# Two mixer layers (convolution with LRU, two attentions) with feed-forward layers

A Trainium2 kernel in Tile, and a series of changes to it. Each change is traced through the code, then its result is given.

`build` collects a list of `steps`, each with weight units and a function, and a final loop emits them in order. For every unit that does not reuse an earlier one a DMA on `nc.sync` fills an `"st"` tile, and unless the unit is `"raw"`, `split` makes a high part on ScalarE and a low part on VectorE or GpSimd, so that `mm3` forms a product from three matmuls into PSUM (tag `"mm"` with 3 slots, `"ax"` with 5). Nearly all [128, 512] activations share tag `"a"` with 67 slots. Side work waits in the deque `bg`, which `runbg` empties by a credit of microseconds, or in `deferred`, whose entries are numbered in weight-bearing steps. Tile derives every semaphore from the order in which the code reads and writes each tile.

## The inputs

The reference program's inputs, by name, type and shape:

~~~text
x: float32 [1, 512, 1024]
norm1_g: float32 [1, 1024]
w_in: float32 [1, 1024, 6656]
b_in: float32 [1, 6656]
conv_dw_w: float32 [1, 31, 1024]
conv_dw_b: float32 [1, 1024]
conv_ln_g: float32 [1, 1024]
conv_ln_b: float32 [1, 1024]
conv_w_out: float32 [1, 1024, 1024]
conv_b_out: float32 [1, 1024]
lru_conv_w: float32 [1, 4, 1280]
lru_conv_b: float32 [1, 1280]
lru_wa: float32 [1, 16, 80, 80]
lru_ba: float32 [1, 1280]
lru_wx: float32 [1, 16, 80, 80]
lru_bx: float32 [1, 1280]
lru_lambda: float32 [1, 1280]
lru_w_out: float32 [1, 1280, 1024]
w_mix_out: float32 [1, 1024, 1024]
norm2_g: float32 [1, 1024]
ffn_w1: float32 [1, 1024, 2816]
ffn_w3: float32 [1, 1024, 2816]
ffn_w2: float32 [1, 2816, 1024]
norm_f_g: float32 [1024]
c_2: float32 [1, 1024]
w_ada_2: float32 [1, 1024, 9216]
b_ada_2: float32 [1, 9216]
g_pre_2: float32 [1, 3, 1024]
g_post_2: float32 [1, 3, 1024]
w_gu1_2: float32 [1, 1024, 5632]
w_dn1_2: float32 [1, 2816, 1024]
w_gu2_2: float32 [1, 1024, 5632]
w_dn2_2: float32 [1, 2816, 1024]
w_in_2: float32 [1, 1024, 8224]
w_a2_2: float32 [1, 16, 512]
b_a_2: float32 [1, 512]
b_f_2: float32 [1, 16]
g_gla_2: float32 [1, 1024]
w_pa_2: float32 [1, 1024, 1024]
w_pb_2: float32 [1, 1024, 1024]
w_out_2: float32 [1, 1024, 1024]
~~~

## The kernel

This version passes the check below. Parts that the changes do not touch are left out, as marked.

~~~python
from collections import deque
from contextlib import ExitStack
import numpy as np
import concourse.bass as bass
import concourse.tile as tile
from concourse import mybir
from concourse.masks import make_identity
F32 = mybir.dt.float32
F32R = mybir.dt.float32r
BF16 = mybir.dt.bfloat16
U8 = mybir.dt.uint8
I32 = mybir.dt.int32
AF = mybir.ActivationFunctionType
ALU = mybir.AluOpType
AX = mybir.AxisListType
P = 128
T = 512
D = 1024
KT = D // P
NFF = 2816 // P
NRNN = 1280 // P
EPS = 1e-6
FULL = (0, T)
HALVES = ((0, T // 2), (T // 2, T))
_COLS = [
    ("norm1_g", 8), ("b_in", 52), ("conv_dw_w", 8 * 31), ("conv_dw_b", 8), ("conv_ln_g", 8),
    ("conv_ln_b", 8), ("conv_b_out", 8), ("lru_conv_w", 10 * 4), ("lru_conv_b", 10), ("lru_ba", 10),
    ("lru_bx", 10), ("lru_lambda", 10), ("norm2_g", 8), ("norm_f_g", 8), ("b_ada_2", 72),
    ("g_pre_2", 24), ("g_post_2", 24), ("b_a_2", 4), ("g_gla_2", 8), ("b_f_2", 1),
]
COL = {}
# ... lines 32 to 35 left out
NCOL = _n
def lru_rows(m, k):
    return {m: (0, 0, 0), m - 1: (1, 0, 64), m + 1: (1, 64, 0)}[k]
def build(tc, I, O, dbg=None):
    nc = tc.nc
    ctx = ExitStack()
    PS = bass.MemoryType.PSUM
    cp = ctx.enter_context(tc.tile_pool(name="cp", bufs=1))
    wp = ctx.enter_context(tc.tile_pool(name="wp", bufs=1))
    sp = ctx.enter_context(tc.tile_pool(name="sp", bufs=1))
    ap = ctx.enter_context(tc.tile_pool(name="ap", bufs=1))
    pp = ctx.enter_context(tc.tile_pool(name="pp", bufs=1, space=PS))
    NA = 67
    NST, NHI, NLO = 5, 5, 5
    LA_D, LA_P = 4, 3
    NKEEP = {"w_mix_out": 3, "w_out": 3, "ffn_w2": 2}
    uid = [0]
    def nm(s):
        uid[0] += 1
        return f"{s}_{uid[0]}"
    def at(dt=F32, n="a"):
        return ap.tile([P, T], dt, tag="a", bufs=NA, name=nm(n))
    def small(w=4, n="s", dt=F32):
        return sp.tile([P, 8], dt, tag="s", bufs=24, name=nm(n))[:, :w]
    def pmm():
        return pp.tile([P, T], F32, tag="mm", bufs=3, name=nm("mm"))
    def pax():
        return pp.tile([P, T], F32, tag="ax", bufs=5, name=nm("ax"))
    act = nc.scalar.activation
    V = nc.vector
    G = nc.gpsimd
    mm = nc.tensor.matmul
    pcol = cp.tile([P, NCOL], F32, name="pcol")
    nc.gpsimd.dma_start(pcol, I["pcol"])
    def col(name, j=0, w=1):
        c = COL[name] + j
        return pcol[:, c:c + w]
    ident = cp.tile([P, P], F32, name="ident")
    make_identity(nc, ident)
    ones = cp.tile([P, P], F32, name="ones")
    G.memset(ones, 1.0)
    steps = []
    def add(units, fn, own=0.0, frac=1.0):
        us = sum(u[2] * u[3] / P * (0.647 * frac - 0.143) for u in units if u[0] == "w")
        steps.append((units, fn, us - own))
    def wunits(name, m, ktiles, cut):
        out, k = [], 0
        for c in cut:
            out.append(("w", I[name][m][:, k:k + c, :], c, P, (name, m, k)))
            k += c
        assert k == ktiles
        return out
    def split(src, hi, lo, eng=None):
        act(hi, src, AF.Copy)
        (eng or V).tensor_tensor(lo, src, hi, ALU.subtract)
    def mm3(out, whi, wlo, xh, xl, start, stop):
        mm(out, whi, xh, start=start, stop=False)
        mm(out, whi, xl, start=False, stop=False)
        mm(out, wlo, xh, start=False, stop=stop)
    def gemm(out, W, rhs, r=FULL, k0=0, K=None, M=P):
        K = len(rhs) if K is None else K
        k = k0
        for hi, lo, kc in W:
            for c in range(kc):
                h, l = rhs[k]
                mm3(out, hi[c][:, :M], lo[c][:, :M], h[:, r[0]:r[1]], l[:, r[0]:r[1]], k == 0, k == K - 1)
                k += 1
    bg = deque()
    credit = [0.0]
    NEXT = object()
    def later(us, fn):
        bg.append((us, fn))
    def runbg(us):
        credit[0] = min(credit[0] + us, 8.0)
        while bg and (bg[0] is NEXT or credit[0] >= 0.5 * bg[0][0]):
            it = bg.popleft()
            if it is NEXT:
                break
            credit[0] -= it[0]
            it[1]()
        if not bg:
            credit[0] = min(credit[0], 0.0)
    def flush(W=None):
        while bg:
            it = bg.popleft()
            if it is not NEXT:
                it[1]()
        credit[0] = 0.0
    deferred, now = [], [0]
    def defer(n, fn):
        deferred.append((now[0] + n, fn))
# ... lines 127 to 147 left out
    def bcast(y, nt):
        return bcast2(diag(y, nt), nt)
# ... lines 150 to 154 left out
    def bcast2(dg, nt):
        R = pax()
        mm(R[:, :nt * P], ones, dg.rearrange("p n t -> p (n t)"), start=True, stop=True)
        return R[:, :nt * P]
    def rms_diag(acc, r, scale=1.0 / D):
        nt = (r[1] - r[0]) // P
        pc = pax()
        rstat(pc, [acc], r)
        a = small(nt)
        V.tensor_scalar(a, pc[:, :nt], scale, EPS, ALU.mult, ALU.add)
        return diag(rsqrt(a, nt), nt)
    def rms_rows(acc, r, scale=1.0 / D):
        return bcast2(rms_diag(acc, r, scale), (r[1] - r[0]) // P)
    def sumsq(acc, src, r, first, scale=1.0, eng=None):
        eng = eng or V
        if first:
            act(acc[:, r[0]:r[1]], src, AF.Square, scale=scale)
        else:
            t = at(n="sq")
            act(t[:, r[0]:r[1]], src, AF.Square, scale=scale)
            eng.tensor_tensor(acc[:, r[0]:r[1]], acc[:, r[0]:r[1]], t[:, r[0]:r[1]], ALU.add)
    def pairs(n):
        return [(at(F32R, "hi"), at(F32R, "lo")) for _ in range(n)]
    def rs(t, r):
        return t[:, r[0]:r[1]]
    dcol = {}
    def derive(name, w, fn):
        t = cp.tile([P, w], F32, name="d_" + name)
# ... lines 183 to 185 left out
    def half(src, w):
        return lambda t: V.tensor_scalar(t, col(src, 0, w), 0.5, None, ALU.mult)
# ... lines 188 to 191 left out
    def mk_decay(t):
        lam = col("lru_lambda", 0, 10)
        e, w, w2, s = (cp.tile([P, 10], F32, name=nm("lam")) for _ in range(4))
# ... lines 195 to 211 left out
    mods = cp.tile([P, 72], F32, name="mods")
    crow = cp.tile([P, D], F32, name="crow")
    gp = cp.tile([P, 24], F32, name="gp")
    gq = cp.tile([P, 24], F32, name="gq")
    gfp = cp.tile([P, 8], F32, name="gfp")
# ... lines 217 to 222 left out
        def fn(W):
            w = W[0][:, 0]
            if n == 0:
                ada["c"] = crow
                nc.gpsimd.dma_start(crow, I["c_2"].partition_broadcast(P))
                act(crow, crow, AF.Silu)
            V.scalar_tensor_tensor(w, w, 1.0, crow, ALU.mult, ALU.mult, accum_out=mods[:, n:n + 1])
        add([("raw", I["w_ada"][n], 1, D)], fn, own=1.2)
    X = [at(n=f"x{m}") for m in range(KT)]
    for m in range(KT):
        nc.sync.dma_start(X[m], I["x"][m])
    H = {}
    def start_norm(W):
        acc = at(n="acc")
        for m in range(KT):
            sumsq(acc, X[m], FULL, m == 0)
        R = rms_rows(acc, FULL)
        H["h"] = pairs(KT)
        for m in range(KT):
            t = at(n="ht")
            V.scalar_tensor_tensor(t, X[m], col("norm1_g", m), R, ALU.mult, ALU.mult)
            split(t, *H["h"][m])
    add([], start_norm)
    def delay(acc, u, d, w, b, first=False):
        if d == 0:
            V.tensor_scalar(acc, u, w, b, ALU.mult, ALU.add)
        elif first:
            V.memset(acc[:, 0:d], 0.0)
            V.tensor_scalar(acc[:, d:], u[:, :T - d], w, None, ALU.mult)
        else:
            V.scalar_tensor_tensor(acc[:, d:], u[:, :T - d], w, acc[:, d:], ALU.mult, ALU.add)
    CV = [None] * KT
    def glu_step(m):
        st = {}
        def fa(W):
            pa = pmm()
            gemm(pa, W, H["h"])
            st["a"] = at(n="ga")
            act(st["a"], pa, AF.Identity, bias=col("b_in", m))
        def fg(W):
            pg = pmm()
# ... lines 264 to 268 left out
            def taps(d0, d1):
                def f():
                    if d0 == 0:
                        cv["p"] = [pax(), pax()]
                    for d in range(d0, d1):
                        w = dcol["hdw"][:, m * 31 + 30 - d:m * 31 + 31 - d]
                        acc = cv["p"][d % 2]
                        delay(acc, u, d, w, col("conv_dw_b", m), first=d < 2)
                return f
# ... lines 278 to 293 left out
    XB = [None] * NRNN
    XBP = [None] * NRNN
    XBN = [None] * NRNN
    def rx_step(j):
        def fn(W):
            pz = pmm()
            gemm(pz, W, H["h"])
            z, xb = at(n="rx"), at(n="xb")
            act(z, pz, AF.Identity, bias=col("b_in", 16 + j))
            for d in range(4):
                delay(xb, z, d, col("lru_conv_w", j * 4 + 3 - d), col("lru_conv_b", j))
            XB[j] = xb
            def parts():
                XBP[j] = (at(F32R, "xbh"), at(F32R, "xbl"))
                split(xb, *XBP[j])
            def sides(m):
                XBN[m] = (at(F32R, "xnh"), at(F32R, "xnl"))
                for q in range(2):
                    for k in (m - 1, m + 1):
                        if m // 5 == k // 5:
                            _, to, fr = lru_rows(m % 5, k % 5)
                            act(XBN[m][q][to:to + 64], XBP[k][q][fr:fr + 64], AF.Copy)
            defer(2, parts)
            for m in (j - 1, j) if j % 5 == 4 else (j - 1,) if j % 5 else ():
                defer(3, lambda m=m: sides(m))
        add(wunits("w_in", 16 + j, KT, [8]), fn, own=2.7)
    GT = {}
    def gate_step(g, m):
        j = g * 5 + m
        side = slice(64 if m == 0 else 0, 64 if m == 4 else P)
        def fn(W):
            (hi, lo, kc), = W
            for q, nmq in ((0, "hba"), (1, "hbx")):
                pg = pmm()
                mm3(pg, hi[2 * q], lo[2 * q], *XBP[j], True, False)
                xh, xl = (t[side] for t in XBN[j])
                mm3(pg, hi[2 * q + 1][side], lo[2 * q + 1][side], xh, xl, False, True)
                th = at(n="gt")
                act(th, pg, AF.Tanh, bias=dcol[nmq][:, j:j + 1], scale=0.5)
                GT[q, j] = th
            r, ith = GT[0, j], GT[1, j]
            tt = at(n="tt")
            act(tt, r, AF.Tanh, bias=pdec[:, j:j + 1], scale=pdec[:, j:j + 1])
            act(r, r, AF.Exp, bias=ndec[:, j:j + 1], scale=ndec[:, j:j + 1])
            a2 = at(n="a2")
            act(a2, r, AF.Square)
            V.scalar_tensor_tensor(tt, a2, 1.0, tt, ALU.add, ALU.mult)
            V.scalar_tensor_tensor(XB[j], ith, 1.0, XB[j], ALU.add, ALU.mult)
            GT[2, j] = tt
        add([("w", I["lru_w"][j], 4, P)], fn, own=1.2)
    def scan_step(g):
        def fn(W):
            for m in range(5):
                j = g * 5 + m
                act(GT[2, j], GT[2, j], AF.Sqrt, scale=0.25)
            for m in range(5):
                j = g * 5 + m
                V.tensor_tensor(XB[j], XB[j], GT[2, j], ALU.mult)
                V.tensor_tensor_scan(XB[j], GT[0, j], XB[j], 0.0, ALU.mult, ALU.add)
        add([], fn, own=6.0)
    HB = [None] * NRNN
    def rg_step(j):
        def fn(W):
            pz = pmm()
            gemm(pz, W, H["h"])
            ge = at(n="ge")
            act(ge, pz, AF.Gelu_apprx_tanh, bias=col("b_in", 26 + j))
            V.tensor_tensor(ge, ge, XB[j], ALU.mult)
            HB[j] = (at(F32R, "hbh"), at(F32R, "hbl"))
            split(ge, *HB[j])
        add(wunits("w_in", 26 + j, KT, [8]), fn, own=1.2)
    pool_steps = [len(steps) + 4, 0]
    for it in "g0 r0 r1 r2 g1 r3 r4 g2 a0 r5 a1 g3 a2 r6 a3 r7 a4 r8 r9 s0 g4 b0 g5 b1 g6 b2 g7 b3 q0 b4 q1 q2 s1 q3 q4 q5 q6 q7 q8 q9".split():
        n = int(it[1])
        {"g": glu_step, "r": rx_step, "q": rg_step, "s": scan_step, "a": lambda m: gate_step(0, m),
         "b": lambda m: gate_step(1, m)}[it[0]](n)
    YB = [None] * KT
    def yb_step(m):
        st = {}
        def fz(W):
            pz = pmm()
            gemm(pz, W, H["h"])
# ... lines 376 to 388 left out
    def ln_mean():
        pc = pax()
        rstat(pc, [H["cs"]], FULL)
        y = small(4)
        V.tensor_scalar(y, pc[:, :4], 1.0 / D, None, ALU.mult)
        H["mean"] = bcast(y, 4)
        H["lnv"] = at(n="lnv")
    def ln_var(m):
        V.tensor_tensor(CV[m], CV[m], H["mean"], ALU.subtract)
        sumsq(H["lnv"], CV[m], FULL, m == 0)
    def ln_rstd():
        H["lnr"] = rms_rows(H["lnv"], FULL)
# ... lines 401 to 418 left out
        def fn(W):
            pz = pmm()
            gemm(pz, W, H["h"])
            TA[m] = at(n="tha")
            act(TA[m], pz, AF.Tanh, bias=dcol["hb_in"][:, 36 + m:37 + m], scale=0.5)
        add(wunits("w_in", 36 + m, KT, [8]), fn)
    def ya_step(m):
        def fn(W):
            py = pmm()
            gemm(py, W, U2)
            y = at(n="ya")
            act(y, py, AF.Identity, bias=col("conv_b_out", m))
            V.scalar_tensor_tensor(y, TA[m], 1.0, y, ALU.add, ALU.mult)
            V.tensor_tensor(y, y, YB[m], ALU.add)
            hi, lo = at(F32R, "m1h"), at(F32R, "m1l")
            act(hi, y, AF.Copy, scale=0.5)
            V.scalar_tensor_tensor(lo, y, 0.5, hi, ALU.mult, ALU.subtract)
            M1.append((hi, lo))
# ... lines 437 to 443 left out
    for m in range(KT):
        ya_step(m)
    def frac(r):
        return (r[1] - r[0]) / T
    def product(name, src, cuts, done, ms, r, own, back=False, between=None):
        st = {}
        K = sum(cuts)
        todo = []
        k0 = 0
        for c in cuts:
            todo += [(m, k0, c) for m in ms]
            k0 += c
        if back:
            todo.reverse()
        count = {m: 0 for m in ms}
        for m, k0, c in todo:
            count[m] += 1
            n = count[m]
            def fn(W, m=m, k0=k0, c=c, n=n):
                if n == 1:
                    st[m] = pmm()
                (hi, lo, _), = W
                for k in range(c):
                    h, l = src[k0 + k]
                    mm3(rs(st[m], r), hi[k], lo[k], rs(h, r), rs(l, r), n == 1 and k == 0,
                        n == len(cuts) and k == c - 1)
                if n == len(cuts):
                    done(rs(st[m], r), m, r)
            add([("w", I[name][m][:, k0:k0 + c, :], c, P, (name, m, k0))], fn, frac=frac(r),
                own=own if n == len(cuts) else 0.0)
            if between:
                between()
    def boundary(name, src, cuts, done, nfull, epi, first_half=None, between=None):
        for m in range(nfull):
            product(name, src, cuts, done, [m], FULL, 0.6, between=between)
        last = list(range(nfull, KT))
        product(name, src, cuts, done, last, HALVES[0], 0.34)
        add([], lambda W: bg.extend(epi(HALVES[0])))
        product(name, src, cuts, done, last, HALVES[1], 0.34, back=True)
        add([], flush)
        add([], lambda W: bg.extend(epi(HALVES[1])))
        if first_half:
            first_half(HALVES[0])
        add([], flush)
    def acc_sumsq(key, src, m, r, scale=1.0):
        if key not in H:
            H[key] = at(n="acc")
            H[key, "seen"] = set()
        seen = H[key, "seen"]
        first = all(t not in seen for t in range(r[0], r[1], T // 2))
        seen.update(range(r[0], r[1], T // 2))
        sumsq(H[key], src, r, first, scale=scale)
    def mix_done(ps, m, r):
        V.tensor_tensor(rs(X[m], r), rs(X[m], r), ps, ALU.add)
        acc_sumsq("acc", rs(X[m], r), m, r)
    def normed(r, R, pre):
        def grp(m0):
            def f():
                ts = []
                for m in range(m0, m0 + 4):
                    t = at(n="ht")
                    pre(m, rs(t, r), R[0])
                    ts.append(t)
                for m in range(m0, m0 + 4):
                    post_split(m, rs(ts[m - m0], r), r)
            return f
        return [(3.3, grp(0)), (3.3, grp(4))]
    SH = [None]
    def post_split(m, t, r):
        h, l = H["h"][m]
        h, l = rs(h, r), rs(l, r)
        if SH[0] is None:
            split(t, h, l)
        else:
            sh = SH[0](m)
            act(h, t, AF.Identity, bias=sh)
            V.scalar_tensor_tensor(l, t, sh, h, ALU.add, ALU.subtract)
    def n2_half(r):
        R = [None]
        def f0():
            if r[0] == 0:
                H["h"] = M1
            R[0] = rms_rows(H["acc"], r)
        def pre(m, t, R):
            V.scalar_tensor_tensor(t, rs(X[m], r), col("norm2_g", m), R, ALU.mult, ALU.mult)
# ... lines 529 to 534 left out
    NH = 6
    NF = 4
# ... lines 537 to 564 left out
        def f(r):
            for j in range(NH):
                ffn_pair(u, PF, j, r) if r[0] == 0 else ffn_pair(u, PF, NH - 1 - j, r, True)
        return f
    def ffn_rest(u, PF, between=None):
        ffn_first(u, PF)(HALVES[1])
        for j in range(NH, NFF):
            ffn_pair(u, PF, j, FULL, between=between)
# ... lines 573 to 592 left out
    def ffn1_done(ps, m, r):
        V.tensor_tensor(rs(X[m], r), rs(X[m], r), ps, ALU.add)
        acc_sumsq("acc", rs(X[m], r), m, r)
        acc_sumsq("acc2", rs(X[m], r), m, r, scale=col("norm_f_g", m))
# ... lines 597 to 614 left out
        def pre(m, t, R):
            V.scalar_tensor_tensor(t, rs(X[m], r), gfp[:, m:m + 1], R, ALU.mult, ALU.mult)
# ... lines 617 to 636 left out
    def post_half(i, src, last=False):
        def epi(r):
            Y = H["Y"]
            Ry, R = [None], [None]
            nt = (r[1] - r[0]) // P
            def f0():
                Ry[0] = rms_diag(H["accy"], r)
            def upd(m0):
                def f():
                    for m in range(m0, m0 + 2):
                        y, x = rs(Y[m], r), rs(X[m], r)
                        V.tensor_tensor(y, y, Ry[0], ALU.mult)
                        V.tensor_tensor(x, x, y, ALU.add)
                        if last:
                            nc.sync.dma_start(O["out"][m][:, r[0]:r[1]], x)
                        else:
                            acc_sumsq("accx", x, m, r)
                return f
            def f2():
                if r[0] == 0:
                    H["h"] = src[:KT]
                    SH[0] = lambda m: mods[:, 24 * (i + 1) + m:24 * (i + 1) + m + 1]
                R[0] = rms_diag(H["accx"], r)
            def f1():
                Ry[0] = bcast2(Ry[0], nt)
            def f3():
                R[0] = bcast2(R[0], nt)
            def pre(m, t, R):
                V.scalar_tensor_tensor(t, rs(X[m], r), gp[:, 8 * (i + 1) + m:8 * (i + 1) + m + 1], R,
                                       ALU.mult, ALU.mult)
            def end():
                if r[1] == T:
                    del H["accy"], H["Y"]
                    H.pop("accx", None)
            out = [(1.3, f0), (0.0, f1)] + [(1.5, upd(m)) for m in range(0, KT, 2)]
            if not last:
                out += [(1.3, f2), (0.0, f3)] + normed(r, R, pre)
            return out + [(0.0, end)]
        return epi
    ffn_rest(u2, PF2)
    HK, HV, HD = 128, 256, 64
    reset = cp.tile([P, T], U8, name="reset")
# ... lines 679 to 681 left out
    LEVELS = [64, 32, 16, 8, 4, 2, 1]
    lmask = cp.tile([P, 7, P], U8, name="lmask")
    maskb = cp.tile([P, P], BF16, name="maskb")
    identb = cp.tile([P, P], BF16, name="identb")
    def mk_masks(W):
# ... lines 687 to 691 left out
        V.tensor_copy(maskb, t[:, :P])
        for l, m in enumerate(LEVELS[1:]):
            q = at(n="mk")[:, :P]
            G.memset(q, 1.0)
# ... lines 696 to 698 left out
                            channel_multiplier=1)
            G.affine_select(qv, qv, pattern=[[2 * m, n], [0, 2 * m]], compare_op=ALU.is_ge, fill=0.0, base=m - 1,
                            channel_multiplier=-1)
            G.affine_select(qv, qv, pattern=[[0, n], [1, 2 * m]], compare_op=ALU.is_ge, fill=0.0, base=-m,
                            channel_multiplier=0)
            V.tensor_copy(lmask[:, l], q)
        V.tensor_copy(lmask[:, 6], ident)
    add([], mk_masks)
    Q, K_, LA, S = [None] * 4, [None] * 4, [None] * 4, {}
    VA, VB, OA, RW = [[], []], [[], []], [], {}
    QH, KH, PR, PTT, OB = {}, {}, {}, {}, [None] * KT
    def small_half(r):
        def fn(W):
            ps = pmm()
            gemm(ps[0:48, r[0]:r[1]], W, H["h"], r, M=48)
            if "al" not in S:
                S["al"], S["fz"] = at(n="al"), at(n="fz")
            act(S["al"][0:16, r[0]:r[1]], ps[0:16, r[0]:r[1]], AF.Copy)
            act(S["fz"][32:48, r[0]:r[1]], ps[32:48, r[0]:r[1]], AF.Identity, bias=col("b_f_2")[32:48])
        add([("w", I["w2sm"], 8, 48, "w2sm")], fn, frac=frac(r) * 2.6)
    def fox_row(h):
        for t, F in zip(KH[h], S["F"]):
            G.dma_start(t[HD:HD + 1], F[32 + h:33 + h])
    def fox_qk(h2, isq, r=FULL, row=True):
        def fn(W):
            ps = pmm()
            gemm(rs(ps, r), W, H["h"], r)
            for e in range(2):
                h = 2 * h2 + e
                L = QH if isq else KH
                if h not in L:
                    L[h] = (at(F32R, "qh" if isq else "kh"), at(F32R, "ql" if isq else "kl"))
                    if isq:
                        G.memset(L[h][0][HD:HD + 1].bitcast(F32), 1.0)
                hi, lo = (t[0:HD, r[0]:r[1]] for t in L[h])
                pe = ps[e * HD:(e + 1) * HD, r[0]:r[1]]
                if isq:
                    act(hi, pe, AF.Copy, scale=HD ** -0.5)
                    V.scalar_tensor_tensor(lo, pe, HD ** -0.5, hi, ALU.mult, ALU.subtract)
                else:
                    split(pe, hi, lo)
                if not isq and row:
                    fox_row(h)
        add(wunits("w2fm", (16 if isq else 24) + h2, KT, [8]), fn, frac=frac(r), own=1.2 * frac(r))
    NPRE, NQA = 1, 3
    def mix_first(r):
        todo = [lambda: small_half(r)]
        for j in range(NQA):
            for isq in (True, False):
                todo.append(lambda j=j, isq=isq: qa_step(j, isq, r))
        for j in range(NPRE):
            for isq in (True, False):
                todo.append(lambda j=j, isq=isq: fox_qk(j, isq, r, False))
        for f in todo if r[0] == 0 else todo[::-1]:
            f()
    def qa_step(j, isq, r=FULL):
        def fn(W):
            ps = pmm()
            gemm(rs(ps, r), W, H["h"], r)
            L = Q if isq else K_
            if L[j] is None:
                L[j] = at(n="qk")
            act(rs(L[j], r), rs(ps, r), AF.Copy, scale=HK ** -0.5 if isq else 1.0)
        add(wunits("w2fm", j if isq else 4 + j, KT, [8]), fn, frac=frac(r))
    boundary("w_dn1", PF2, CUT22, lambda *a: y_done(0, *a), NF, post_half(0, PF2), mix_first)
    mix_first(HALVES[1])
    xd = ctx.enter_context(tc.tile_pool(name="xd", bufs=1, space=bass.MemoryType.DRAM)).tile([KT, P, T], F32, name="xd")
    def x_out(W):
        for m in range(KT):
            nc.sync.dma_start(xd[m], X[m])
            X[m] = None
    def x_in(W):
        for m in range(KT):
            X[m] = at(n="x")
            nc.sync.dma_start(X[m], xd[m])
# ... lines 774 to 784 left out
    def forget(W):
# ... lines 786 to 788 left out
        F = at(n="F")
# ... lines 790 to 809 left out
    VST = {}
    def v_steps(g, dst, k0=0, k1=4):
        st = VST.setdefault(g, {})
        for kp in range(k0, k1):
            def fn(W, kp=kp):
                if kp == 0:
                    st["ps"] = [pax() for _ in range(4)]
                (hi, lo, kc), = W
                for c in range(2):
                    k = 2 * kp + c
                    h, l = H["h"][k]
                    for t in range(4):
                        sl = slice(t * P, (t + 1) * P)
                        o = st["ps"][t]
                        mm(o, h[:, sl], hi[c], start=k == 0, stop=False)
                        mm(o, l[:, sl], hi[c], start=False, stop=False)
                        mm(o, h[:, sl], lo[c], start=False, stop=k == 7)
                if kp == 3:
                    for t in range(4):
                        dst.append((at(F32R, "vh"), at(F32R, "vl")))
                        split(st["ps"][t], *dst[t])
            add([("w", I["w2v"][g, kp], 2, T)], fn, own=2.4 if kp == 3 else 0.0)
    def r_step(j):
        def fn(W):
            ps = pmm()
            gemm(ps, W, H["h"])
            w = at(n="rw")
            act(w, ps, AF.Tanh, scale=0.5)
            V.scalar_tensor_tensor(w, w, 1.0, ps, ALU.add, ALU.mult)
            RW[j] = w
        add(wunits("w2fm", 8 + j, KT, [8]), fn, own=0.6)
    ITAU = 1.0 / 16.0
    def gla_level(h, l):
        def f():
            m = LEVELS[l]
            b, q, k = LA[h], Q[h], K_[h]
            n = T // (2 * m)
            v = lambda t: t.rearrange("p (n c) -> p n c", c=2 * m)
            if l == 0:
                S["A", h] = at(n="A")
                G.memset(S["A", h], 0.0)
            E = at(n="E")
            bv, ev = v(b), v(E)
            ref = bv[:, :, m - 1:m].to_broadcast([P, n, m])
            V.tensor_tensor(ev[:, :, :m], ref, bv[:, :, :m], ALU.subtract)
            V.tensor_tensor(ev[:, :, m:], bv[:, :, m:], ref, ALU.subtract)
            act(E, E, AF.Exp, scale=ITAU)
            V.tensor_tensor(ev[:, :, :m], ev[:, :, :m], v(k)[:, :, :m], ALU.mult)
            V.tensor_tensor(ev[:, :, m:], ev[:, :, m:], v(q)[:, :, m:], ALU.mult)
            ps = pax()
            for j in range(4):
                sl = slice(j * P, (j + 1) * P)
                mm(ps[:, sl], E[:, sl], E[:, sl], start=True, stop=True)
            A3, p3 = (t.rearrange("p (n t) -> p n t", t=P) for t in (S["A", h], ps))
            if m == 64:
                V.tensor_copy(A3[0:64, :, 64:], p3[0:64, :, 64:])
            else:
                V.copy_predicated(A3, lmask[:, l - 1].unsqueeze(1).to_broadcast([P, 4, P]), p3)
        return f
    def gla_diag(h):
        def f():
            ps = pax()
            for j in range(4):
                sl = slice(j * P, (j + 1) * P)
                mm(ps[:, sl], K_[h][:, sl], Q[h][:, sl], start=True, stop=True)
            A3, p3 = (t.rearrange("p (n t) -> p n t", t=P) for t in (S["A", h], ps))
            V.copy_predicated(A3, lmask[:, 6].unsqueeze(1).to_broadcast([P, 4, P]), p3)
        return f
    def gla_off(h):
        def f():
            b, q, k = LA[h], Q[h], K_[h]
            blk = lambda t, j, n=1: t[:, j * P:(j + n) * P]
            tot = small(4)
            V.tensor_scalar(tot, b.rearrange("p (n t) -> p n t", t=P)[:, :, P - 1], ITAU, None, ALU.mult)
            et = small(4)
            act(et, tot, AF.Exp)
            eq, ek = at(n="eq"), at(n="ek")
            act(blk(eq, 1, 2), blk(b, 1, 2), AF.Exp, scale=ITAU)
            act(blk(eq, 0), blk(b, 3), AF.Exp, scale=ITAU)
            V.tensor_tensor(blk(eq, 1, 2), blk(eq, 1, 2), blk(q, 1, 2), ALU.mult)
            V.tensor_tensor(blk(eq, 0), blk(eq, 0), blk(q, 3), ALU.mult)
            V.tensor_scalar(blk(eq, 3), blk(eq, 0), et[:, 2:3], None, ALU.mult)
            for j in range(3):
                act(blk(ek, j), blk(b, j), AF.Exp, scale=-ITAU, bias=tot[:, j:j + 1])
            V.tensor_tensor(blk(ek, 0, 3), blk(ek, 0, 3), blk(k, 0, 3), ALU.mult)
            V.tensor_scalar(blk(ek, 3), blk(ek, 0), et[:, 1:2], None, ALU.mult)
            p0, p1 = pax(), pax()
            mm(p0[:, 0:P], blk(ek, 0), blk(eq, 1), start=True, stop=True)
            mm(p0[:, P:3 * P], blk(ek, 3), blk(eq, 2, 2), start=True, stop=True)
            mm(p1[:, 0:2 * P], blk(ek, 1), blk(eq, 2, 2), start=True, stop=True)
            mm(p1[:, 2 * P:3 * P], blk(ek, 2), blk(eq, 0), start=True, stop=True)
            A = S.pop(("A", h))
            hl = [(at(F32R, "Ah"), at(F32R, "Al")) for _ in range(3)]
            dst = [(0, 0), (1, 0), (2, 0), (2, 2)]
            for j, (i, o) in enumerate(dst):
                split(blk(A, j), blk(hl[i][0], o), blk(hl[i][1], o))
            for i, o, n, src in ((0, 1, 3, p0[:, 0:3 * P]), (1, 1, 2, p1[:, 0:2 * P]), (2, 1, 1, p1[:, 2 * P:3 * P])):
                split(src, blk(hl[i][0], o, n), blk(hl[i][1], o, n))
            S["AT", h] = [tuple(blk(hl[i][q], o, 4 - j) for q in (0, 1)) for j, (i, o) in enumerate(dst)]
        return f
    def gla_out(h):
        def f():
            AT = S.pop(("AT", h))
            acc = at(n="acc")
            os = []
            for i in range(2):
                ps = pax()
                c = slice((h % 2) * HV + i * P, (h % 2) * HV + (i + 1) * P)
                for j in range(4):
                    vh, vl = VA[h // 2][j]
                    mm3(ps[:, j * P:], vh[:, c], vl[:, c], *AT[j], j == 0, j == 3)
                o = at(n="oa")
                act(o, ps, AF.Copy)
                sumsq(acc, ps, FULL, i == 0)
                os.append(o)
            R = rms_rows(acc, FULL, 1.0 / HV)
            for i, o in enumerate(os):
                j = 2 * h + i
                V.scalar_tensor_tensor(o, o, col("g_gla_2", j), R, ALU.mult, ALU.mult)
                V.scalar_tensor_tensor(o, o, 0.5, RW.pop(j), ALU.mult, ALU.mult)
                OA.append(o)
        return f
    def push(fs):
        add([], lambda W: bg.extend(fs))
    def gla(h):
        return [(2.0, gla_level(h, l)) for l in range(7)] + [(0.6, gla_diag(h)), (3.2, gla_off(h)), (4.0, gla_out(h))]
    def fox_scores(h):
        q, k = QH.pop(h), KH.pop(h)
        mx, sm = small(4), small(4)
        Pt = [at(n="p") for _ in range(3)]
        dst = [Pt[2][:, 3 * P:], Pt[1][:, 0:2 * P], Pt[2][:, 0:3 * P], Pt[0]]
        for i in (3, 2, 1, 0):
            n = (i + 1) * P
            ps = pax()
            c = slice(i * P, (i + 1) * P)
            mm(ps[:, :n], q[0][0:HD + 1, c], k[0][0:HD + 1, :n], start=True, stop=False)
            mm(ps[:, :n], q[0][0:HD + 1, c], k[1][0:HD + 1, :n], start=False, stop=False)
            mm(ps[:, :n], q[1][0:HD, c], k[0][0:HD, :n], start=False, stop=False)
            mm(ps[:, i * P:n], identb, maskb, start=False, stop=True)
            V.tensor_reduce(mx[:, i:i + 1], ps[:, :n], axis=AX.X, op=ALU.max, negate=True)
            act(dst[i], ps[:, :n], AF.Exp, bias=mx[:, i:i + 1], accum_out=sm[:, i:i + 1])
        V.reciprocal(sm, sm)
        for i in (3, 2, 1, 0):
            V.tensor_scalar(dst[i], dst[i], sm[:, i:i + 1], None, ALU.mult)
        PR[h] = dst
    def fox_trans(h):
        src = PR.pop(h)
        out = []
        hl = [(at(F32R, "pth"), at(F32R, "ptl")) for _ in range(3)]
        for b, js in enumerate(((0,), (1,), (2, 3))):
            ps = pax()
            o = 0
            for j in js:
                out.append((b, o, 4 - j))
                for i in range(j, 4):
                    nc.tensor.transpose(ps[:, o * P:(o + 1) * P], src[i][:, j * P:(j + 1) * P], ident)
                    o += 1
            split(ps[:, :o * P], hl[b][0][:, :o * P], hl[b][1][:, :o * P])
        PTT[h] = [tuple(hl[b][q][:, o * P:(o + n) * P] for q in (0, 1)) for b, o, n in out]
    def fox_out(h):
        pt = PTT.pop(h)
        ps = pax()
        c = slice((h % 8) // 2 * P, (h % 8) // 2 * P + P)
        for j in range(4):
            vh, vl = VB[h // 8][j]
            mm3(ps[:, j * P:], vh[:, c], vl[:, c], *pt[j], j == 0, j == 3)
        if OB[h // 2] is None:
            OB[h // 2] = (at(F32R, "obh"), at(F32R, "obl"))
        q = slice((h % 2) * HD, (h % 2) * HD + HD)
        hi, lo = OB[h // 2]
        split(ps[q], hi[q], lo[q])
    def slot(n):
        def fn(W):
            if n < 16:
                fox_scores(n)
            if 0 <= n - 2 < 16:
                fox_out(n - 2)
            if 0 <= n - 1 < 16:
                fox_trans(n - 1)
        add([], fn, own=5.0 if n < 16 else 2.0)
    TG, T2, MG, OAP = [None] * KT, [None] * KT, [], []
    def gate(wj, m):
        def fn(W):
            ps = pmm()
            gemm(ps, W, H["h"])
            TG[m] = at(n="mg")
            act(TG[m], ps, AF.Tanh, scale=0.5)
        add(wunits("w2fm", wj, KT, [8]), fn)
    def val_b(m):
        def fn(W):
            ps = pmm()
            gemm(ps, W, OB)
            V.scalar_tensor_tensor(TG[m], TG[m], 1.0, ps, ALU.add, ALU.mult)
            T2[m] = TG[m]
        add(wunits("w_pb", m, KT, [8]), fn, own=0.6)
    def val_a(m):
        def fn(W):
            ps = pmm()
            gemm(ps, W, OAP)
            y = TG[m]
            V.scalar_tensor_tensor(y, y, 1.0, ps, ALU.add, ALU.mult)
            V.tensor_tensor(y, y, T2[m], ALU.add)
            hi, lo = at(F32R, "mh"), at(F32R, "ml")
            act(hi, y, AF.Copy, scale=0.5)
            V.scalar_tensor_tensor(lo, y, 0.5, hi, ALU.mult, ALU.subtract)
            MG.append((hi, lo))
        add(wunits("w_pa", m, KT, [8]), fn, own=1.8)
    def side_b(m):
        gate(40 + m, m)
        val_b(m)
# ... lines 1020 to 1025 left out
    for n in range(16):
        fill.pop(0)()
        if n == 16:
            add([], decays)
        slot(n)
    add([], decays)
    for f in fill:
        f()
    v_steps(0, VA[0], 0, 2)
    slot(16)
    v_steps(0, VA[0], 2, 4)
    slot(17)
    r_step(2)
    r_step(3)
    push(gla(0) + gla(1))
    for m in range(4):
        side_b(m)
    v_steps(1, VA[1])
    for j in range(NQA, 4):
        qa_step(j, True)
        qa_step(j, False)
    for j in range(4, 8):
        r_step(j)
    push(gla(2) + gla(3))
    for m in range(4, KT):
        side_b(m)
    for m in range(KT):
        gate(32 + m, m)
        if m == 4:
            add([], x_in)
    def oa_split(W):
        flush()
        for o in OA:
            OAP.append((at(F32R, "oah"), at(F32R, "oal")))
            split(o, *OAP[-1])
    add([], oa_split)
    for m in range(KT):
        val_a(m)
    boundary("w_out", MG, [8], lambda *a: y_done(1, *a), 0, post_half(1, MG), ffn_first(u3, PF3))
    ffn_rest(u3, PF3)
    boundary("w_dn2", PF3, CUT22, lambda *a: y_done(2, *a), NF, post_half(2, PF3, last=True))
    flat, of_step, kept = [], [], set()
    for units, _, _ in steps:
        ids = []
        for u in units:
            key = u[4] if len(u) > 4 else None
            near = [i for i in range(max(0, len(flat) - 16), len(flat)) if key and flat[i][1] == key]
            if near and (near[-1] in kept or near[-1] >= len(flat) - NHI):
                ids.append(near[-1])
            elif near and len([k for k in kept if k > len(flat) - 24]) < NKEEP.get(key[0], 0):
                kept.add(near[-1])
                ids.append(near[-1])
            else:
                ids.append(len(flat))
                flat.append((u, key))
        of_step.append(ids)
    last = {}
    for i, ids in enumerate(of_step):
        for n in ids:
            last[n] = i
    staged, ready = {}, {}
    pos = {"d": 0, "p": 0}
    def dma_to(n):
        while pos["d"] < min(n, len(flat)):
            kind, src, kc, w = flat[pos["d"]][0][:4]
            st = wp.tile([P, 8 * P], F32, tag="st", bufs=NST, name=nm("st"))
            st = st[:, :kc * w].rearrange("p (k c) -> p k c", c=w)
            nc.sync.dma_start(st, src)
            staged[pos["d"]] = st
            pos["d"] += 1
    def prep_one(step):
        n = pos["p"]
        kind, src, kc, w = flat[n][0][:4]
        dma_to(n + 1)
        st = staged.pop(n)
        if kind == "raw":
            ready[n] = st
        else:
            his, los = [], []
            if n in kept:
                for c in range(0, kc, T // w):
                    e = min(kc, c + T // w)
                    hi, lo = (at(F32R, t)[:, :(e - c) * w].rearrange("p (k c) -> p k c", c=w) for t in ("khi", "klo"))
                    split(st[:, c:e], hi, lo)
                    his += [hi[:, k] for k in range(e - c)]
                    los += [lo[:, k] for k in range(e - c)]
            else:
                hi = wp.tile([P, 8 * P], F32R, tag="whi", bufs=NHI, name=nm("whi"))
                lo = wp.tile([P, 8 * P], F32R, tag="wlo", bufs=NLO, name=nm("wlo"))
                hi, lo = (t[:, :kc * w].rearrange("p (k c) -> p k c", c=w) for t in (hi, lo))
                split(st, hi, lo, G if n in on_pool else None)
                his += [hi[:, k] for k in range(kc)]
                los += [lo[:, k] for k in range(kc)]
            ready[n] = (his, los, kc)
        pos["p"] += 1
    def live(step):
        return sum(1 for n, v in ready.items() if isinstance(v, tuple) and n not in kept and last[n] >= step)
    on_pool = set()
    for i, ids in enumerate(of_step):
        if pool_steps[0] <= i < pool_steps[1]:
            on_pool.update(n for n in ids if n % 3 != 2)
    top = 0
    for i, (units, fn, slack) in enumerate(steps):
        ids = of_step[i]
        top = max([top] + [n + 1 for n in ids])
        while pos["p"] < top:
            prep_one(i)
        while pos["p"] < min(len(flat), top + LA_P) and (flat[pos["p"]][0][0] == "raw" or live(i) < NHI):
            prep_one(i)
        dma_to(pos["p"] + LA_D)
        if ids:
            now[0] += 1
            run_deferred(now[0])
        fn([ready[n] for n in ids])
        for n in ids:
            if last[n] == i:
                del ready[n]
        runbg(slack * (1.3 if ln_steps[0] <= i < ln_steps[1] else 1.0))
    ctx.close()
def pack(inputs):
    f = {k: np.asarray(v) for k, v in inputs.items()}
    A = {}
    def cols(v):
        v = np.asarray(v).reshape(-1, P)
        return v.T
    parts = []
    for name, w in _COLS:
# ... lines 1153 to 1157 left out
        elif name == "b_f_2":
            c = np.zeros((P, 1), np.float32)
            c[32:48, 0] = v.reshape(16)
        else:
            c = cols(v)
        assert c.shape == (P, w), (name, c.shape)
        parts.append(c)
    A["pcol"] = np.ascontiguousarray(np.concatenate(parts, axis=1))
    A["x"] = np.ascontiguousarray(f["x"][0].T.reshape(KT, P, T))
    def blocks(w):
        k, m = w.shape
        return np.ascontiguousarray(w.reshape(k // P, P, m // P, P).transpose(2, 1, 0, 3))
# ... lines 1170 to 1200 left out
def kernel(**inputs):
# ... lines 1202 to 1205 left out
    I = {n: nc.dram_tensor(n, a.shape, mybir.dt.from_np(a.dtype), kind="ExternalInput").ap()
         for n, a in arrays.items()}
    out = nc.dram_tensor("out", (KT, P, T), F32, kind="ExternalOutput").ap()
# ... lines 1209 to 1214 left out
~~~

## The check

Each version is built for the chip and then run in the instruction-level simulator with its race detector on. The run must end, and the outputs must be finite and agree with the reference within bounds. A version can fail by a data race (a PSUM bank conflict among them), a semaphore race, a deadlock, NaN or inf, wrong values, a read of memory that it has not written, or a refusal by the build. The simulator fills memory that was never written with NaN and refuses most reads of bytes that still belong to an earlier tile. Tile gives a tile its slot at its first write; tiles of one tag take their slots in the order in which the code first writes them, while other ready work may be reordered; a deadlock over slots is found when the kernel is built.

## Change 1, to the kernel above

~~~diff
--- before.py
+++ after.py
@@ -312,7 +312,8 @@
                     for k in (m - 1, m + 1):
                         if m // 5 == k // 5:
                             _, to, fr = lru_rows(m % 5, k % 5)
-                            act(XBN[m][q][to:to + 64], XBP[k][q][fr:fr + 64], AF.Copy)
+                            nc.sync.dma_start(XBN[m][q][to:to + 64].bitcast(F32),
+                                              XBP[k][q][fr:fr + 64].bitcast(F32))
             defer(2, parts)
             for m in (j - 1, j) if j % 5 == 4 else (j - 1,) if j % 5 else ():
                 defer(3, lambda m=m: sides(m))
@@ -363,7 +364,8 @@
             split(ge, *HB[j])
         add(wunits("w_in", 26 + j, KT, [8]), fn, own=1.2)
     pool_steps = [len(steps) + 4, 0]
-    for it in "g0 r0 r1 r2 g1 r3 r4 g2 a0 r5 a1 g3 a2 r6 a3 r7 a4 r8 r9 s0 g4 b0 g5 b1 g6 b2 g7 b3 q0 b4 q1 q2 s1 q3 q4 q5 q6 q7 q8 q9".split():
+    for it in ("g0 r0 r1 r2 r3 r4 g1 a0 r5 a1 g2 a2 r6 a3 g3 a4 r7 s0 g4 r8 r9 b0 g5 b1 g6 b2 g7 b3 b4 s1 "
+               "q0 q1 q2 q3 q4 q5 q6 q7 q8 q9").split():
         n = int(it[1])
         {"g": glu_step, "r": rx_step, "q": rg_step, "s": scan_step, "a": lambda m: gate_step(0, m),
          "b": lambda m: gate_step(1, m)}[it[0]](n)
~~~

The change makes the half-tile copies in `sides` DMAs on `nc.sync` over F32 views instead of ScalarE copies, and reorders the glu, rx, gate, scan and rg steps. Two things are to be checked: whether the deferred `parts` and `sides` have filled `XBP[j]` and `XBN[j]` before each `gate_step` reads them, and whether the new order keeps tag `"a"` within its 67 slots.

`rx_step` defers `parts` by 2 counted steps and `sides` by 3. Counting only r and gate steps, with `r4` at s, `sides(0)` to `sides(4)` fall due at s, s+1, s+2, s+3, s+3; `a0` to `a4` stand at s+1, s+3, s+4, s+6, s+7. With `r9` at u, `sides(5)` to `sides(9)` are due at u-2, u+1, u+2, u+3, u+3; `b0` to `b4` stand at u+1 to u+5. Glu steps only widen the gaps, so every gate follows its copies. Both DMA views are F32, so nothing is cast; the Trainium skill's DMA page ties casts to the GpSimd queue.

`s0` now precedes `r8` and `r9`, so ten `GT` tiles end before the second group fills. Counting deferred tiles as already written, `b0` meets `X` 8, `H["h"]` 16, `XB` 10, `XBP` and `XBN` 20, `CV` 5, `H["cs"]` 1: 60, and 64 with its two `gt`, `tt` and `a2`. Eight of these, `XBP[9]` and `XBN[7]` to `XBN[9]`, are not yet due there. `a4` meets 54, and 58 with its own four, and the q steps climb from 43 to 53. These resident tiles stay below 67, and the old order, which passes, puts the same set of steps in front of `b0`.

Verdict: it passes the check.

Result: the version passed the check.

## Change 2, on top of change 1

~~~diff
--- before.py
+++ after.py
@@ -719,8 +719,8 @@
             act(S["fz"][32:48, r[0]:r[1]], ps[32:48, r[0]:r[1]], AF.Identity, bias=col("b_f_2")[32:48])
         add([("w", I["w2sm"], 8, 48, "w2sm")], fn, frac=frac(r) * 2.6)
     def fox_row(h):
-        for t, F in zip(KH[h], S["F"]):
-            G.dma_start(t[HD:HD + 1], F[32 + h:33 + h])
+        for i, F in enumerate(S["F"]):
+            G.dma_start(KH[h][0][HD + i:HD + i + 1], F[32 + h:33 + h])
     def fox_qk(h2, isq, r=FULL, row=True):
         def fn(W):
             ps = pmm()
@@ -729,10 +729,13 @@
                 h = 2 * h2 + e
                 L = QH if isq else KH
                 if h not in L:
-                    L[h] = (at(F32R, "qh" if isq else "kh"), at(F32R, "ql" if isq else "kl"))
+                    L[h] = (at(F32R, "qa" if isq else "ka"), at(F32R, "qb" if isq else "kb"))
                     if isq:
-                        G.memset(L[h][0][HD:HD + 1].bitcast(F32), 1.0)
-                hi, lo = (t[0:HD, r[0]:r[1]] for t in L[h])
+                        G.memset(L[h][0][HD:HD + 2].bitcast(F32), 1.0)
+                a, b = (rs(t, r) for t in L[h])
+                hi, lo = a[0:HD], b[HD:] if isq else b[0:HD]
+                copy = b[0:HD] if isq else b[HD:]
+                G.dma_start(copy.bitcast(F32), hi.bitcast(F32))
                 pe = ps[e * HD:(e + 1) * HD, r[0]:r[1]]
                 if isq:
                     act(hi, pe, AF.Copy, scale=HD ** -0.5)
@@ -858,6 +861,12 @@
             act(E, E, AF.Exp, scale=ITAU)
             V.tensor_tensor(ev[:, :, :m], ev[:, :, :m], v(k)[:, :, :m], ALU.mult)
             V.tensor_tensor(ev[:, :, m:], ev[:, :, m:], v(q)[:, :, m:], ALU.mult)
+            S["E", h, l] = E
+        return f
+    def gla_join(h, l):
+        def f():
+            m = LEVELS[l]
+            E = S.pop(("E", h, l))
             ps = pax()
             for j in range(4):
                 sl = slice(j * P, (j + 1) * P)
~~~

The change gives the `QH` and `KH` tiles a new row layout, with DMA copies of the high part and both `S["F"]` rows in one tile, and splits `gla_join` from `gla_level`. Two things are to be checked: whether `hi` has been written when the `G.dma_start` into `copy` reads it, and whether the row slices in `fox_scores` pair the operands as the new layout places them.

`G.dma_start(copy.bitcast(F32), hi.bitcast(F32))` stands before `pe = ...` and before `act(hi, pe, AF.Copy, scale=HD ** -0.5)`. The first call is `fox_qk(0, True, ...)` from `mix_first(HALVES[0])`. There the new `"qa"` tile has one earlier write, `G.memset(L[h][0][HD:HD + 2].bitcast(F32), 1.0)`, which takes the slot and fills rows 64 and 65. The DMA reads rows 0 to 63, columns 0 to 255, and none of them has been written. Tile follows code order, so `act` is held behind this read. The bytes still belong to an earlier tile of tag `"a"`, and the read is refused; a chip would copy stale data into `b`.

`fox_scores` keeps its old slices. `q[1][0:HD]` now holds the copy of the high part, since the low part went to `b[HD:]`; row 64 of `k[1]` holds key data, and row 65 of `k[0]` is never multiplied. The scores would be wrong as well. `gla_join` is also absent from the list in `gla(h)`. Both faults come later: `mix_first` precedes every `slot` and every `push(gla(...))`.

Verdict: it reads memory that it has not written, or goes out of bounds.

Result: the version read memory that it had not written, or went out of bounds.

~~~text
RuntimeError: Attempt to read data for sbuf tensor qa_1760_11040 (id: 1495) accessed memory that's potentially conflicting with
  - pfl_1465_9000 (line 57, 
~~~

## Change 3, on top of change 1

~~~diff
--- before.py
+++ after.py
@@ -238,11 +238,16 @@
             sumsq(acc, X[m], FULL, m == 0)
         R = rms_rows(acc, FULL)
         H["h"] = pairs(KT)
-        for m in range(KT):
-            t = at(n="ht")
-            V.scalar_tensor_tensor(t, X[m], col("norm1_g", m), R, ALU.mult, ALU.mult)
-            split(t, *H["h"][m])
-    add([], start_norm)
+        ts = []
+        for m in range(KT + 1):
+            if m < KT:
+                ts.append(at(n="ht"))
+                V.scalar_tensor_tensor(ts[m], X[m], col("norm1_g", m), R, ALU.mult, ALU.mult)
+                act(H["h"][m][0], ts[m], AF.Copy)
+            if m >= 1:
+                h, l = H["h"][m - 1]
+                V.tensor_tensor(l, ts[m - 1], h, ALU.subtract)
+    start_norm(None)
     def delay(acc, u, d, w, b, first=False):
         if d == 0:
             V.tensor_scalar(acc, u, w, b, ALU.mult, ALU.add)
@@ -363,7 +368,7 @@
             HB[j] = (at(F32R, "hbh"), at(F32R, "hbl"))
             split(ge, *HB[j])
         add(wunits("w_in", 26 + j, KT, [8]), fn, own=1.2)
-    pool_steps = [len(steps) + 4, 0]
+    pool_steps = [0, 0]
     for it in ("g0 r0 r1 r2 r3 r4 g1 a0 r5 a1 g2 a2 r6 a3 g3 a4 r7 s0 g4 r8 r9 b0 g5 b1 g6 b2 g7 b3 b4 s1 "
                "q0 q1 q2 q3 q4 q5 q6 q7 q8 q9").split():
         n = int(it[1])
~~~

The change runs `start_norm` at once instead of as a step, lags each low-part subtraction one iteration behind its `act`, and sets the start of `pool_steps` to zero. Two things are to be checked: whether everything `start_norm` reads is defined and written when it is called, and whether each low tile of `H["h"]` is formed from its own `ts` entry and a finished high tile.

The call `start_norm(None)` stands below `nc.sync.dma_start(X[m], I["x"][m])`, the load of `pcol`, `G.memset(ones, 1.0)`, `H = {}` and the definitions of `sumsq`, `rms_rows`, `bcast2` and `pairs`. Its body does not use `W`. Tile makes each `AF.Square` wait for the DMA of its `X[m]`. `H["h"]` is bound before the step loop calls any `gemm`. In its last loop it holds `X` 8, `H["h"]` 16 and two `ts` of the 67 slots.

The loop makes 9 trips. Trips 0 to 7 append `ts[m]` and write `H["h"][m][0]`; trips 1 to 8 subtract with `ts[m - 1]` and `H["h"][m - 1]`. That gives 8 high and 8 low tiles with matching indices. ScalarE writes each high part one trip before VectorE reads it, and Tile puts a wait on that dependency.

The lower end of `pool_steps` only selects `G` or `V` in `split(st, hi, lo, G if n in on_pool else None)`. All three operands are SBUF tiles of `wp`; the Trainium skill's GPSIMD page bars that engine from PSUM, which this `split` does not touch. The subtraction is unchanged.

Verdict: it passes the check.

Result: the version passed the check.
